# A change to a kernel

A Trainium2 kernel in raw Bass. Each change is traced through the code before it is run; then its result is given, and at the end why.

## The inputs

From the reference program:

~~~python
D_MODEL = 2048
BATCH = 1
SEQ = 256
DEPTH = 1
F32 = jnp.float32
CHUNK = 64
N_META = 16
N_MIXERS = 3
CONV_WIDTH = 31
MLA_HEADS = D_MODEL // 128
MLA_Q_LORA = D_MODEL // 4
MLA_KV_LORA = D_MODEL // 8
MLA_NOPE = 128
MLA_ROPE = 64
MLA_V = 128
ROPE_THETA = 10000.0
Q_BLOCK = 128
HGRN_HEAD_DIM = 128
HGRN_HEADS = D_MODEL // HGRN_HEAD_DIM
HGRN_BLOCK = 16
N_EXPERTS = 32
N_GROUPS = 4
EXPERTS_PER_GROUP = N_EXPERTS // N_GROUPS
TOP_K = 2
EXPERT_FF = D_MODEL // 4
MOE_BLOCK = 256
DEEPNORM_ALPHA = (2 * DEPTH) ** 0.25
DEEPNORM_BETA = (8 * DEPTH) ** -0.25
N_CONV_LAYERS = len(range(0, DEPTH, N_MIXERS))
N_MLA_LAYERS = len(range(1, DEPTH, N_MIXERS))
N_HGRN_LAYERS = len(range(2, DEPTH, N_MIXERS))
LN_EPS = 1e-5
RMS_EPS = 1e-6
kernel_name = 'hybrid_chunk_causal_conv_mla_hgrn2_moe'
~~~

The reference program's inputs, by name, type and shape:

~~~text
x: float32 [1, 256, 2048]
meta_tokens: float32 [16, 2048]
ln_mix_g: float32 [1, 2048]
ln_mix_b: float32 [1, 2048]
ln_ffn_g: float32 [1, 2048]
ln_ffn_b: float32 [1, 2048]
conv_pw1_w: float32 [1, 2048, 4096]
conv_pw1_b: float32 [1, 4096]
conv_dw_w: float32 [1, 31, 2048]
conv_dw_b: float32 [1, 2048]
conv_ln_g: float32 [1, 2048]
conv_ln_b: float32 [1, 2048]
conv_pw2_w: float32 [1, 2048, 2048]
conv_pw2_b: float32 [1, 2048]
mla_wdq: float32 [0, 2048, 512]
mla_q_norm_g: float32 [0, 512]
mla_wuq: float32 [0, 512, 3072]
mla_wdkv: float32 [0, 2048, 320]
mla_kv_norm_g: float32 [0, 256]
mla_wukv: float32 [0, 256, 4096]
mla_wo: float32 [0, 2048, 2048]
hgrn_w_in: float32 [0, 2048, 8192]
hgrn_lb_logits: float32 [1, 2048]
hgrn_norm_g: float32 [0, 128]
hgrn_wo: float32 [0, 2048, 2048]
router_w: float32 [2048, 32]
router_b: float32 [32]
moe_w_gate: float32 [1, 32, 2048, 512]
moe_w_up: float32 [1, 32, 2048, 512]
moe_w_down: float32 [1, 32, 512, 2048]
~~~

## The kernel

This version passes the check below. Parts that the changes do not touch are left out, as marked.

~~~python
import concourse.bass as bass
from concourse import mybir
from concourse.bass import ds
from contextlib import ExitStack
D = 2048
SEQ = 256
META = 16
LEN = META + SEQ
TAPS = 31
E = 32
GROUPS = 4
PER = E // GROUPS
FF = 512
P = 128
KT = D // P
TT = SEQ // P
SLOTS = 64
BLOCKS = SEQ // SLOTS
ALPHA = 2.0 ** 0.25
LN_EPS = 1e-5
PAD = TAPS - 1 - META
PAR = 5 + TAPS
RING = 12
RAW = 4
PARTS = 4
W1_CHUNKS = 2 * KT
W_CHUNKS = W1_CHUNKS + KT
QUAD = 4
QUADS = E // QUAD
PW2_LEAD = 2
MID_QUAD = 4
N_CONSTS = 9
BEGUN = 2
SUMMED = 4
DVE_TAPS = TAPS - BEGUN - SUMMED
WARM = 30
PIECES = (4, 2)
WARM_PIECE = 8
AFTER_LOGITS = 24
TERMS = 17
PAIR_OF = (0, 1, 2, 1)
TILE_OPS = DVE_TAPS + 3
SHIFT_TILES = 4
SHIFTED = ((0, 4),)
SQUARED = ((4, 8), (8, 12), (12, 14), (14, 15), (0, 4), (15, 16))
NORMED = ((0, 1), (1, 2), (2, 4), (4, 8), (8, 12), (12, 16))
def build(nc, xT_in, x_in, par_in, w1, w2, b2, ln1_g, ln1_b, ln2_g, ln2_b, rw_in, rb_in, wg, wu, wd, out):
    f32, bf16, u32, i32 = mybir.dt.float32, mybir.dt.bfloat16, mybir.dt.uint32, mybir.dt.int32
    f32r = mybir.dt.float32r
    ALU, ACT, AX = mybir.AluOpType, mybir.ActivationFunctionType, mybir.AxisListType
    ctx = ExitStack()
    with ctx:
        def sb(name, shape, dt=f32):
            return ctx.enter_context(nc.sbuf_tensor(name, shape, dt))
        def sem(name):
            return ctx.enter_context(nc.semaphore(name))
        def under(name, shape):
            with nc.sbuf_tensor(name, shape, f32r) as tensor:
                return tensor
        with nc.sbuf_tensor("ring_r", [P, RING, 2048], f32r) as ring_r, \
                nc.sbuf_tensor("xT_r", [P, KT, LEN], f32r) as xT_r:
# ... lines 62 to 73 left out
        gain_bias_r = under("gain_bias_r", [P, 2, D])
        b2_rows = gain_bias_r[0:2, 1, :]
        ln_parts = gain_bias_r[:, 0, 0:4 * KT].rearrange("p (w a k) -> p w a k", w=2, a=2)
        h_lo_all = sb("h_lo_all", [P, 2, D])
        gain, bias = (conv[:, 8 * a:8 * a + 8, :].rearrange("p k t -> p (k t)") for a in range(2))
        gain_cols, bias_cols = sb("gain_cols", [P, KT]), sb("bias_cols", [P, KT])
        gain_k, bias_k = sb("gain_k", [P, KT]), sb("bias_k", [P, KT])
        row_sums = sb("row_sums", [P, 2, E])
        offset = sb("offset", [P, TT, E])
        par = sb("par", [P, KT * PAR])
        glu_sig = sb("glu_sig", [P, 2, LEN])
        u = sb("u", [P, 2, PAD + LEN])
        terms_r = under("terms_r", [P, TERMS, SEQ])
        terms = sb("terms", [P, TERMS, SEQ])
        mean_sb, rstd_c, var_c, newton = (terms[:, m, :] for m in range(TERMS - 4, TERMS))
        total_c, shift = terms[:, TERMS - 6, :], terms[:, TERMS - 5, :]
        minus_half = sb("minus_half", [P, TT])
        ones = sb("ones", [P, P])
        mean_w = sb("mean_w", [P, P])
        ident = sb("ident", [P, P])
        ident_alpha = sb("ident_alpha", [P, P])
        b2_cols = sb("b2_cols", [P, KT])
        b2_parts = sb("b2_parts", [P, 2, KT], f32r)
        ones_r = sb("ones_r", [64, P], f32r)
        before = sb("before", [P, P], bf16)
        ones_b = sb("ones_b", [P, P], bf16)
        rw = sb("rw", [P, KT * E])
        logit_parts = glu_sig[:, 0, 0:SEQ]
        norm_tmp = glu_sig[:, 1, 0:TT]
        rb = sb("rb", [P, E])
        stats = sb("stats", [P, TT, 4, 6])
# ... lines 105 to 132 left out
        def by_k(t, g):
            return h[:, t, g * 1024:(g + 1) * 1024].rearrange("p (n c) -> p c n", c=8)
# ... lines 135 to 143 left out
        ps = ctx.enter_context(nc.psum_tensor("ps", [P, 8, 512], f32))
        def running(j):
            bank = 7 - j % 2
            return ps[:, bank, 0:SEQ], ps[:, bank, SEQ:2 * SEQ]
        def products_of(j):
            return terms[:, SUMMED * (j % 2):SUMMED * (j % 2) + SUMMED, :]
# ... lines 150 to 158 left out
        ps_shift, ps_mean, ps_var = ps[:, 5, 0:SEQ], ps[:, 5, 0:SEQ], ps[:, 4, 0:SEQ]
        ps_end = ps[:, 4:6, :]
        ps_gain = ps[:, 0:3, :]
        SCALED_BANK = (6, 7, 3, 4)
        ROWS_BANK = (6, 2)
        ROWS_AT = (0, 32)
# ... lines 165 to 172 left out
        w_first_hi, w_first_lo = ([sem(f"{n}{c}_pieces") for c in range(2)] for n in ("w_hi", "w_lo"))
# ... lines 174 to 178 left out
        w_hi = sem("w_hi")
# ... lines 180 to 182 left out
        s_hi_s, s_lo_s = sem("s_hi_s"), sem("s_lo_s")
        glu_s = sem("glu_s")
        made = sem("made")
        begun = sem("begun")
        taps = sem("taps")
        pool_terms = sem("pool_terms")
        pooled = sem("pooled")
        sums = sem("sums")
        kept = sem("kept")
        ones_r_s = sem("ones_r_s")
        b2_hi, b2_lo, b2_rows_s = sem("b2_hi"), sem("b2_lo"), sem("b2_rows_in")
        shift_ps, shifted = sem("shift_ps"), sem("shifted")
        centred = sem("centred")
        squared = sem("squared")
        var_in = sem("var_in")
        root = sem("root")
        var_ready = sem("var_ready")
        root_made = sem("root_made")
        pool_steps = sem("pool_steps")
        scaled = sem("scaled")
        silu_c = sem("silu_c")
        pw2 = sem("pw2")
        step = sem("step")
        cols_s = sem("cols_in")
        scaled_rw = sem("scaled_rw")
        rows_sum_in, sums_ps, sums_sb = sem("rows_sum_in"), sem("sums_ps"), sem("sums_sb")
        raw_0, raw_1 = sem("raw_0"), sem("raw_1")
        rows_ps = sem("rows_ps")
        ln_hi, ln_lo, ln_rows_s = sem("ln_hi"), sem("ln_lo"), sem("ln_rows_in")
        normed = sem("normed")
        hT_ps = sem("hT_ps")
# ... lines 214 to 245 left out
        def wait(eng, s, value):
            if isinstance(value, int) and value <= 0:
                return
            eng.wait_ge(s, value)
        w1_v = w1.rearrange("(p k) n -> p k n", k=KT)
        DVE_LOWS = (1,)
        def piece(c, q):
            size = KT // PIECES[c]
            return slice(q * size, (q + 1) * size)
        def by_rows(chunk):
            return chunk.rearrange("p (k n) -> p k n", k=KT)
        def first_rounded(eng, c, q):
            if q < PIECES[c] - 1:
                eng.wait_ge(w_first_hi[c], q + 1)
            else:
                eng.wait_ge(w_hi, c + 1)
        def low_made(eng, n):
            if isinstance(n, int) and n <= max(DVE_LOWS):
                if n in DVE_LOWS:
                    eng.wait_ge(w_lo_dve, DVE_LOWS.index(n) + 1)
                else:
                    eng.wait_ge(w_lo, n + 1 - sum(m < n for m in DVE_LOWS))
            else:
                eng.wait_ge(w_lo, n + 1 - len(DVE_LOWS))
        def raw_slot(n):
            return n % RAW
        def hi_slot(n):
            return RAW + 2 * (n % PARTS)
        def lo_slot(n):
            return RAW + 2 * (n % PARTS) + 1
# ... lines 276 to 278 left out
        LOADS = [("gate", 0, 0), ("up", 0, 2), ("gate", 1, 4), ("up", 1, 6), ("down", 0, 8), ("down", 1, 10)]
        def landed_before(s):
            return W_CHUNKS // RAW if s < RAW else 0
        def chunk_used(eng, s, items):
            if not (isinstance(items, int) and items <= 0):
                eng.wait_ge(freed[s], items)
        def last_use(kind, s):
            return s // 4 * 4 + 3 if kind != "down" else s + 1
        def in_halves(n):
            return isinstance(n, int) and n == 1
        def normed_in(k):
            return [a <= k < b for a, b in NORMED].index(True)
        def in_advance(n):
            return isinstance(n, int) and n == 2
        def n_is_first(n):
            return isinstance(n, int) and n == 0
        UP_END, DOWN_END = 7, 11
        def expert_of(m):
            return m % E
        def block_of(m):
            return m // E
        def load_quads(eng):
            eng.wait_ge(pairs_s, 1)
            return eng.value_load(quads_i[0:1, 0:1], min_val=QUADS, max_val=BLOCKS * QUADS)
        def load_last(eng):
            return eng.value_load(quads_i[0:1, 1:2], min_val=QUADS - 1, max_val=BLOCKS * QUADS - 1)
        def load_late(eng):
            return eng.value_load(quads_i[0:1, 3:4], min_val=MID_QUAD, max_val=(BLOCKS - 1) * QUADS + MID_QUAD)
        def load_late_adds(eng):
            return eng.value_load(quads_i[0:1, 4:5], min_val=16 * MID_QUAD - 8,
                                  max_val=16 * ((BLOCKS - 1) * QUADS + MID_QUAD) - 8)
        def load_last_adds(eng):
            return eng.value_load(quads_i[0:1, 2:3], min_val=16 * (QUADS - 1) - 8, max_val=16 * (BLOCKS * QUADS - 1) - 8)
        @block.sync
        def _(sp):
            def first_pieces(c, col, xT_v):
                for q in range(PIECES[c]):
                    ks = piece(c, q)
                    if c == 0:
                        sp.dma_start(xT[:, ks, :], xT_v[:, ks, :]).then_inc(xT_in_s[q], 16)
                    landed = w_first_in[c][q] if q < PIECES[c] - 1 else arrived[raw_slot(c)]
                    sp.dma_start(by_rows(ring[:, raw_slot(c), :])[:, ks, :], w1_v[:, ks, ds(col, P)]
                                 ).then_inc(landed, 16)
# ... lines 322 to 334 left out
            def pw2_chunk(k):
                n = W1_CHUNKS + k
                low_made(sp, n - RAW)
                sp.dma_start(ring[:, raw_slot(n), :], w2[k * P:(k + 1) * P, :]).then_inc(arrived[raw_slot(n)], 16)
# ... lines 339 to 342 left out
            for dst, src in ((gain_cols, ln1_g), (bias_cols, ln1_b)):
                sp.dma_start(dst[:, :], src.rearrange("o (k p) -> p (o k)", p=P),
                             allow_slow_non_contiguous=True).then_inc(cols_s, 16)
            for dst, src in ((gain_k, ln1_g), (bias_k, ln1_b)):
                sp.dma_start(dst[:, :].rearrange("p (g c) -> p g c", g=2),
# ... lines 348 to 354 left out
            for k in range(RAW):
                pw2_chunk(k)
            sp.wait_ge(w_used, W1_CHUNKS)
            sp.dma_start(h[:, :, :], x_in.rearrange("(t p) d -> p t d", p=P)).then_inc(x_s, 16)
            for k in range(RAW, KT - 1):
# ... lines 360 to 411 left out
            def quad(i):
                for q in range(QUAD):
                    expert_chunks(QUAD * i + q, expert_of(QUAD * i + q), q)
# ... lines 415 to 436 left out
        def _(pool):
            n_marks = [0]
            def mark(ins):
                n_marks[0] += 1
                ins.then_inc(marks, 1)
                pool.wait_ge(marks, n_marks[0])
            def const(ins):
                ins.then_inc(consts, 1)
# ... lines 445 to 462 left out
            def low(n, c):
                pool.wait_ge(w_hi, n + 1)
                nc.gpsimd.tensor_tensor(ring_r[:, lo_slot(c), :], ring[:, raw_slot(c), :],
                                        ring_r[:, hi_slot(c), :].bitcast(f32), ALU.subtract).then_inc(w_lo, 1)
            def pool_sum(tile, j):
                part = products_of(j)
                last = isinstance(tile, int) and tile == KT - 1
                pool.wait_ge(pool_terms, tile + 1)
                nc.gpsimd.tensor_tensor(part[:, 0:2, :], part[:, 0:2, :], part[:, 2:4, :], ALU.add
                                        ).then_inc(pool_steps, 1)
                pool.wait_ge(pool_steps, tile + 1)
                nc.gpsimd.tensor_tensor(part[:, 0, :], part[:, 0, :], part[:, 1, :], ALU.add
                                        ).then_inc(pool_steps if last else pooled, 1)
                if last:
                    pool.wait_ge(pool_steps, KT + 1)
                    nc.gpsimd.tensor_tensor(part[:, 0, :], part[:, 0, :], shift, ALU.subtract).then_inc(pooled, 1)
            def low_pass(i, tiles=4):
                for j in range(tiles):
                    low(8 * i + 2 * j + PARTS, 2 * j % 4)
                    low(8 * i + 2 * j + 1 + PARTS, (2 * j + 1) % 4)
                    pool_sum(4 * i + j, j)
            def shift_tiles(a, b):
                pool.wait_ge(kept, b)
                pool.wait_ge(shifted, 1)
                part = conv[:, a:b, :]
                nc.gpsimd.tensor_tensor(part, part, shift.rearrange("p (o t) -> p o t", o=1)
                                        .broadcast_to([P, b - a, SEQ]), ALU.subtract).then_inc(centred, 1)
            def inverse_root(count, dst, var):
                pool.wait_ge(var_ready, count)
                nc.gpsimd.tensor_tensor(dst, var, minus_half[:, 0:dst.shape[1]], ALU.pow).then_inc(root_made, 1)
            for q in range(PIECES[0]):
                first_rounded(pool, 0, q)
                hi, lo, raw = (by_rows(a)[:, piece(0, q), :] for a in (
                    ring_r[:, hi_slot(0), :], ring_r[:, lo_slot(0), :], ring[:, raw_slot(0), :]))
                nc.gpsimd.tensor_tensor(lo, raw, hi.bitcast(f32), ALU.subtract
                                        ).then_inc(w_lo if q == PIECES[0] - 1 else w_first_lo[0], 1)
            for n in range(1, PARTS):
                if n not in DVE_LOWS:
                    low(n, n)
            pool.wait_ge(b2_hi, 1)
            nc.gpsimd.tensor_tensor(b2_parts[:, 1, :], b2_cols[:, :], b2_parts[:, 0, :].bitcast(f32),
                                    ALU.subtract).then_inc(b2_lo, 1)
            with pool.Fori(0, KT // 4 - 1) as i:
                low_pass(i)
            low_pass(KT // 4 - 1, tiles=3)
            for a, b in SHIFTED:
                shift_tiles(a, b)
            pool_sum(KT - 1, 3)
            for n in range(W1_CHUNKS + 2, W_CHUNKS):
                low(n, n % 4)
            for t in range(TT):
                inverse_root(1 + t, rstd[:, t:t + 1], mv[:, t, 1:2])
            pool.wait_ge(primed, 1)
            for n in range(4):
                t, g = n % 2, n // 2
                part = slice(8 * g, 8 * g + 8)
                pool.wait_ge(h_hi_s, n + 1)
                nc.gpsimd.tensor_tensor(h_lo[:, t, part, :], by_k(t, g), h_hi[:, t, part, :].bitcast(f32),
                                        ALU.subtract).then_inc(h_lo_s, 1)
            inverse_root(1 + TT, rstd[:, :], mv[:, :, 1])
            pool.wait_ge(bias2_s, 16)
            for c in range(4):
                cols = slice(c * 512, (c + 1) * 512)
                pool.wait_ge(scaled_r, c + 1)
                nc.gpsimd.tensor_tensor(result[:, 1, cols], result[:, 1, cols], bias[:, cols], ALU.add
                                        ).then_inc(out_pool, 1)
        @block.scalar
        def _(act):
            def preload(func):
                act.preload_act_table(func)
            def high(n, c):
                act.wait_ge(arrived[raw_slot(c)], 16 * (n - c) // RAW + 16 * (c // RAW) + 16)
                wait(act, w_used, n - PARTS + 1)
                nc.scalar.activation(ring_r[:, hi_slot(c), :], ring[:, raw_slot(c), :], ACT.Copy
                                     ).then_inc(w_hi, 1)
            preload(ACT.Sigmoid)
            for c in range(2):
                for q in range(PIECES[c]):
                    ks, last = piece(c, q), q == PIECES[c] - 1
                    if c == 0:
                        act.wait_ge(xT_in_s[q], 16)
                        nc.scalar.activation(x_hi[:, ks, :], xT[:, ks, :], ACT.Copy).then_inc(x_hi_s, 1)
                    act.wait_ge(arrived[raw_slot(c)] if last else w_first_in[c][q], 16)
                    nc.scalar.activation(by_rows(ring_r[:, hi_slot(c), :])[:, ks, :],
                                         by_rows(ring[:, raw_slot(c), :])[:, ks, :], ACT.Copy
                                         ).then_inc(w_hi if last else w_first_hi[c], 1)
            for n in range(2, PARTS):
                high(n, n)
            act.wait_ge(b2_s, 16)
            nc.scalar.activation(b2_parts[:, 0, :], b2_cols[:, :], ACT.Copy).then_inc(b2_hi, 1)
            act.wait_ge(par_s, 16)
            def gates_of(i):
                for j in range(4):
# ... lines 556 to 559 left out
                    def gate():
                        act.wait_ge(w_used, 2 * tile + 2)
                        wait(act, made, tile - 1)
                        nc.scalar.activation(glu_sig[:, j % 2, :], ps[:, 2 * PAIR_OF[j] + 1, 0:LEN], ACT.Sigmoid,
                                             bias=par[:, ds(at + 1, 1)]).then_inc(glu_s, 1)
# ... lines 565 to 569 left out
                    else:
                        high(2 * tile + PARTS, 2 * j + PARTS)
                        gate()
                        if isinstance(i, int) and tile == SHIFT_TILES + 1:
                            act.wait_ge(shift_ps, 1)
                            nc.scalar.activation(shift, ps_shift, ACT.Copy, scale=KT / SHIFT_TILES).then_inc(shifted, 1)
                    if not last and not first:
                        high(2 * tile + 1 + PARTS, 2 * j + 1 + PARTS)
# ... lines 578 to 598 left out
            def keep_before(i, j):
                tile = 4 * i + j - 1
                act.wait_ge(taps, tile * TILE_OPS + TILE_OPS)
                nc.scalar.activation(conv[:, ds(tile, 1), :].rearrange("p o t -> p (o t)"),
                                     running((j + 3) % 4)[1], ACT.Copy).then_inc(kept, 1)
            gates_of(0)
            act.wait_ge(consts, N_CONSTS)
            nc.scalar.activation(ones_r[:, :], ones[0:64, :], ACT.Copy).then_inc(ones_r_s, 1)
            gates_of(1)
            with act.Fori(2, KT // 4 - 1) as i:
                gates_of(i)
            gates_of(KT // 4 - 1)
            for c, (a, b) in enumerate(SQUARED):
                if (a, b) in SHIFTED:
                    act.wait_ge(centred, SHIFTED.index((a, b)) + 1)
                else:
                    act.wait_ge(taps, (b - 1) * TILE_OPS + DVE_TAPS + (3 if b < KT else 2))
                nc.scalar.activation(squares[:, a:b, :], conv[:, a:b, :], ACT.Square).then_inc(squared, 1)
                if c == 2:
                    high(W1_CHUNKS + 3, 3)
            preload(ACT.Sqrt)
            act.wait_ge(var_in, 1)
            nc.scalar.activation(rstd_c, var_c, ACT.Sqrt).then_inc(root, 1)
            preload(ACT.Silu)
            for k in range(KT):
                if k == NORMED[-1][0]:
                    high(W1_CHUNKS + PARTS, PARTS)
                act.wait_ge(scaled, normed_in(k) + 1)
                nc.scalar.activation(conv[:, k, :], conv[:, k, :], ACT.Silu,
                                     scale=par[:, k * PAR + 3:k * PAR + 4],
                                     bias=par[:, k * PAR + 4:k * PAR + 5]).then_inc(silu_c, 1)
            act.wait_ge(cols_s, 64)
            for w, cols in enumerate((gain_k, bias_k)):
                nc.scalar.activation(ln_parts[:, w, 0, :], cols[:, :], ACT.Copy).then_inc(ln_hi, 1)
            for n in range(W1_CHUNKS + PARTS + 1, W_CHUNKS):
                high(n, n)
            preload(ACT.Sigmoid)
            for n in range(4, 4 * TT):
# ... lines 637 to 642 left out
            for n in range(4):
                t, half = n // 2, n % 2
                act.wait_ge(hT_ps, n + 1)
                nc.scalar.activation(hT[:, 8 * half:8 * half + 8, t * P:(t + 1) * P],
                                     ps[:, 4 * t + 2 * half:4 * t + 2 * half + 2, :]
                                     .rearrange("p b (k c) -> p (b k) c", c=P), ACT.Copy).then_inc(hT_sb, 1)
            act.wait_ge(logits, 1)
            nc.scalar.activation(logit_parts[:, 0:P], ps[:, 0, 0:P], ACT.Copy).then_inc(logit_sb, 1)
            def high_rows(n):
                t, g = n % 2, n // 2
                act.wait_ge(normed, t + 1)
                nc.scalar.activation(h_hi[:, t, 8 * g:8 * g + 8, :], by_k(t, g), ACT.Copy).then_inc(h_hi_s, 1)
            high_rows(0)
            act.wait_ge(logit_sum, 1)
# ... lines 657 to 661 left out
            def copy_x(i):
                chunk_used(act, UP_END, QUAD * i)
                for b in range(8):
                    act.wait_ge(x_ps, 8 * i + b + 1)
                    for k in (2 * b, 2 * b + 1):
                        ins = nc.scalar.activation(xgT[:, k, :, :].rearrange("p i s -> p (i s)"),
                                                   ps_x[:, b % 2, k % 2 * 256:(k % 2 + 1) * 256], ACT.Identity,
                                                   scale=gain_k[:, k:k + 1], bias=bias_k[:, k:k + 1])
                    ins.then_inc(x_sb, 1)
# ... lines 671 to 710 left out
            act.wait_ge(end_y[1], 3)
            nc.scalar.activation(ps_gain[:, 2, :], gain[:, 2 * 512:3 * 512], ACT.Copy).then_inc(gain_ps, 1)
            act.wait_ge(rstd_2, 1)
            for c in range(4):
                act.wait_ge(centred_g, c + 1)
                part = result[:, 1, c * 512:(c + 1) * 512]
                nc.scalar.activation(part, part, ACT.Copy, scale=rstd[:, 1:2]).then_inc(scaled_r, 1)
        @block.vector
        def _(dve):
            n_step, n_root = [0], [0]
            def done(ins):
                n_step[0] += 1
                ins.then_inc(step, 1)
                dve.wait_ge(step, n_step[0])
            def inverse_root(root, var, tmp):
                tmp = tmp[:, 0:1]
                n_root[0] += 1
                dve.wait_ge(root_made, n_root[0])
                refine(root, var, tmp)
            def refine(root, var, tmp, signal=None):
                done(nc.vector.tensor_tensor(tmp, root, root, ALU.mult))
                done(nc.vector.tensor_tensor(tmp, tmp, var, ALU.mult))
                done(nc.vector.tensor_scalar(tmp, tmp, -0.5, 1.5, ALU.mult, ALU.add))
                ins = nc.vector.tensor_tensor(root, root, tmp, ALU.mult)
                if signal is None:
                    done(ins)
                else:
                    ins.then_inc(signal, 1)
# ... lines 739 to 751 left out
            def make_u(tile):
                j = tile % 4
                dve.wait_ge(glu_s, tile + 1)
                nc.vector.scalar_tensor_tensor(
                    out=u[:, tile % 2, PAD:PAD + LEN], in0=ps[:, 2 * PAIR_OF[j], 0:LEN],
                    scalar=par[:, tile * PAR:tile * PAR + 1], in1=glu_sig[:, tile % 2, :],
                    op0=ALU.add, op1=ALU.mult).then_inc(made, 1)
            def conv_tile(tile):
                at = tile * PAR
# ... lines 761 to 764 left out
                for k in range(DVE_TAPS):
                    dst = sums_ab[k % 2]
                    if k > 1:
                        dve.wait_ge(taps, count + k - 1)
                    nc.vector.scalar_tensor_tensor(out=dst, in0=u[:, tile % 2, k:k + SEQ],
                                                   scalar=par[:, at + 5 + k:at + 6 + k], in1=dst,
                                                   op0=ALU.mult, op1=ALU.add).then_inc(taps, 1)
                if tile + 1 < KT:
                    make_u(tile + 1)
                rest = products_of(tile)[:, 0, :]
                dve.wait_ge(pooled, tile + 1)
                dve.wait_ge(taps, count + DVE_TAPS)
                nc.vector.tensor_tensor(rest, sums_ab[0], rest, ALU.add).then_inc(taps, 1)
                dve.wait_ge(taps, count + DVE_TAPS + 1)
                if tile == KT - 1:
                    nc.vector.tensor_tensor(conv[:, tile, :], sums_ab[1], rest, ALU.add).then_inc(taps, 1)
                    return
                nc.vector.tensor_tensor(sums_ab[1], sums_ab[1], rest, ALU.add).then_inc(taps, 1)
                dve.wait_ge(taps, count + DVE_TAPS + 2)
                if tile >= SHIFT_TILES:
                    dve.wait_ge(shifted, 1)
                    nc.vector.tensor_tensor(conv[:, tile, :], sums_ab[1], shift, ALU.subtract).then_inc(taps, 1)
                elif tile == 0:
                    nc.vector.tensor_copy(total_c, sums_ab[1]).then_inc(taps, 1)
                else:
                    nc.vector.tensor_tensor(total_c, sums_ab[1], total_c, ALU.add).then_inc(taps, 1)
            make_u(0)
            for tile in range(KT):
                conv_tile(tile)
            def over_tiles(row, a, b):
                return row.rearrange("p (o t) -> p o t", o=1).broadcast_to([P, b - a, SEQ])
            def centre_tiles(c):
                a, b = NORMED[c]
                dve.wait_ge(centred, len(SHIFTED))
                part = conv[:, a:b, :]
                done(nc.vector.tensor_tensor(part, part, over_tiles(mean_sb, a, b), ALU.subtract))
            def scale_tiles(c):
                a, b = NORMED[c]
                part = conv[:, a:b, :]
                nc.vector.tensor_tensor(part, part, over_tiles(rstd_c, a, b), ALU.mult).then_inc(scaled, 1)
            def split_tiles(c):
                a, b = NORMED[c]
                dve.wait_ge(silu_c, b)
                nc.vector.tensor_copy(s_hi[:, a:b, :], conv[:, a:b, :]).then_inc(s_hi_s, 1)
                dve.wait_ge(s_hi_s, c + 1)
                nc.vector.tensor_tensor(s_lo[:, a:b, :], conv[:, a:b, :], s_hi[:, a:b, :].bitcast(f32),
                                        ALU.subtract).then_inc(s_lo_s, 1)
            dve.wait_ge(sums, 1)
            done(nc.vector.tensor_copy(mean_sb, ps_mean))
            done(nc.vector.tensor_tensor(newton, ps_mean, mean_sb, ALU.mult))
            dve.wait_ge(sums, 2)
            nc.vector.scalar_tensor_tensor(out=var_c, in0=ps_var, scalar=LN_EPS, in1=newton,
                                           op0=ALU.add, op1=ALU.subtract).then_inc(var_in, 1)
            for c in range(2):
                centre_tiles(c)
            dve.wait_ge(root, 1)
            done(nc.vector.reciprocal(rstd_c, rstd_c))
            refine(rstd_c, var_c, newton)
            for c in range(2):
                scale_tiles(c)
            split_tiles(0)
            for c in range(2, len(NORMED)):
                centre_tiles(c)
                scale_tiles(c)
                split_tiles(c - 1)
            split_tiles(len(NORMED) - 1)
            dve.wait_ge(rw_s, 16)
            dve.wait_ge(cols_s, 64)
            rw_k = rw[:, :].rearrange("p (k e) -> p k e", e=E)
            for cols, dst in ((bias_cols, bias_rw.rearrange("p (k e) -> p k e", e=E)), (gain_cols, rw_k)):
                nc.vector.tensor_tensor(dst, rw_k, cols[:, :].rearrange("p (k o) -> p k o", o=1)
                                        .broadcast_to([P, KT, E]), ALU.mult).then_inc(scaled_rw, 1)
            dve.wait_ge(scaled_rw, 2)
            for a, part in enumerate((bias_rw, rw[:, :])):
# ... lines 839 to 844 left out
            def norm_stats(t):
                for c in range(4 if t == 0 else 0):
                    cols = slice(c * 512, (c + 1) * 512)
                    dve.wait_ge(pw2, c + 1)
                    nc.vector.scalar_tensor_tensor(out=h[:, 0, cols], in0=h[:, 0, cols], scalar=ALPHA, in1=ps[:, c, :],
                                                   op0=ALU.mult, op1=ALU.add).then_inc(raw_0, 1)
                for c in range(4):
                    dve.wait_ge((raw_0, raw_1)[t], c + 1)
                    ins = nc.vector.bn_stats(stats[:, t, c, :], h[:, t, c * 512:(c + 1) * 512])
                done(ins)
                done(nc.vector.bn_aggr(mv[:, t, :], stats[:, t, :, :].rearrange("p c s -> p (c s)")))
                nc.vector.tensor_scalar(mv[:, t, 1:2], mv[:, t, 1:2], LN_EPS, None, ALU.add).then_inc(var_ready, 1)
            def logit_offset(t):
                inverse_root(rstd[:, t:t + 1], mv[:, t, 1:2], norm_tmp)
                done(nc.vector.tensor_scalar(offset[:, t, :], row_sums[:, 1, :], mv[:, t, 0:1], rstd[:, t:t + 1],
                                             ALU.mult, ALU.mult))
                done(nc.vector.tensor_tensor(offset[:, t, :], row_sums[:, 0, :], offset[:, t, :], ALU.subtract))
            def normalise(t):
                dve.wait_ge(hT_ps, 2 + 2 * t)
                nc.vector.tensor_scalar(h[:, t, :], h[:, t, :], mv[:, t, 0:1], rstd[:, t:t + 1],
                                        ALU.subtract, ALU.mult).then_inc(normed, 1)
            norm_stats(0)
            dve.wait_ge(sums_ps, 1)
# ... lines 868 to 925 left out
            def pick_slots(i, rank=rank):
                wait(dve, x_ps, 8 * i)
                wait(dve, weighted, i)
                nc.vector.tensor_tensor(
                    pick[:, :, :, :],
                    slot_no[:, ds(block_of(QUAD * i), 1), :].rearrange("p (o i) s -> p o i s", o=1)
                    .broadcast_to([P, TT, QUAD, SLOTS]),
                    rank[:, :, ds(expert_of(QUAD * i), QUAD)].rearrange("p t (i o) -> p t i o", o=1)
                    .broadcast_to([P, TT, QUAD, SLOTS]), ALU.is_equal).then_inc(picked_s, 1)
# ... lines 935 to 967 left out
            def add_rows(adds, banks, skip_last=False):
                for k in banks:
                    if skip_last and k % 4 == 3:
                        continue
                    dve.wait_ge(add_ps, adds + k + 1)
                    part = h[:, k // 4, k % 4 * 512:(k % 4 + 1) * 512]
                    nc.vector.tensor_tensor(part, part, ps_add[:, k % 2, :], ALU.add).then_inc(added, 1)
            def scale_rows(half):
                dve.wait_ge(rows_ps, half + 1)
                part = h[:, :, half * 1024:(half + 1) * 1024]
                gain_1, bias_1 = (ps[:, bank:bank + 2, :].rearrange("p (o b) n -> p o (b n)", o=1)
                                  .broadcast_to([P, TT, 1024]) for bank in ROWS_BANK)
                nc.vector.scalar_tensor_tensor(out=part, in0=part, scalar=ALPHA, in1=gain_1,
                                               op0=ALU.mult, op1=ALU.mult).then_inc(total_0, 1)
                dve.wait_ge(total_0, 2 * half + 1)
                nc.vector.scalar_tensor_tensor(out=part, in0=bias_1, scalar=ALPHA, in1=part,
                                               op0=ALU.mult, op1=ALU.add).then_inc(total_0, 1)
                dve.wait_ge(total_0, 2 * half + 2)
# ... lines 986 to 1042 left out
            def end_rows(c):
                dve.wait_ge(end_ps, c + 1)
                nc.vector.tensor_copy(y[SLOTS:P, c * 512 + 256:(c + 1) * 512], ps_y[SLOTS:P, c % 2, 0:256]
                                      ).then_inc(end_y[1], 1)
            def end_add(c):
                cols = slice(c * 512, (c + 1) * 512)
                for t in range(TT):
                    dve.wait_ge(add_ps, adds + 2 * c + t + 1)
                    if c < 3:
                        nc.vector.tensor_tensor(h[:, t, cols], h[:, t, cols], ps_add[:, t, :], ALU.add
                                                ).then_inc(added, 1)
                for t in range(TT):
                    if c < 3:
                        dve.wait_ge(added, adds - 2 + 2 * c + t + 1)
                    ins = nc.vector.bn_stats(stats[:, t, c, :], h[:, t, cols] if c < 3 else ps_end[:, t, :])
                return ins
# ... lines 1059 to 1070 left out
            def centre(t, c):
                cols = slice(c * 512, (c + 1) * 512)
                src, by = (h[:, t, cols], ps_gain[:, c, :]) if c < 3 else (ps_end[:, t, :], gain[:, cols])
                return nc.vector.scalar_tensor_tensor(
                    out=ps[:, SCALED_BANK[c], :] if t == 0 else result[:, 1, cols], in0=src,
                    scalar=mv[:, t, 0:1], in1=by, op0=ALU.subtract, op1=ALU.mult)
# ... lines 1077 to 1087 left out
            for c in range(5):
                if c < 4:
                    centre(0, c).then_inc(centred_0, 1)
                if c > 0:
                    cols = slice((c - 1) * 512, c * 512)
                    dve.wait_ge(centred_0, c)
                    nc.vector.scalar_tensor_tensor(out=result[:, 0, cols], in0=ps[:, SCALED_BANK[c - 1], :],
                                                   scalar=rstd[:, 0:1], in1=bias[:, cols],
                                                   op0=ALU.mult, op1=ALU.add).then_inc(out_dve, 1)
        @block.tensor
        def _(pe):
            def pw1_piece(c, q, part):
# ... lines 1100 to 1112 left out
                return mm
            def pw1_part(n, c, bank, part, ks):
                w_part, x_part = ((0, x_hi), (0, x_lo), (1, x_hi))[part]
                w = ring_r[:, (hi_slot(c), lo_slot(c))[w_part], :].rearrange("p (k n) -> p k n", k=KT)
                if part == 0:
                    pe.wait_ge(w_hi, n + 1)
                if part == 2:
                    low_made(pe, n)
                for k in ks:
                    mm = nc.tensor.matmul(ps[:, bank, 0:LEN], w[:, k, :], x_part[:, k, :],
                                          start=(part == 0 and k == 0), stop=(part == 2 and k == KT - 1))
                return mm
            def shift_mean():
                pe.wait_ge(consts, N_CONSTS)
                pe.wait_ge(made, 3)
                pe.wait_ge(glu_s, 3)
                pe.wait_ge(taps, SHIFT_TILES * TILE_OPS)
                nc.tensor.matmul(ps_shift, mean_w[:, :], total_c, start=True, stop=True).then_inc(shift_ps, 1)
            def pw1_pass(i, begin=0, shift_at=None):
                for c in range(begin, 8):
# ... lines 1133 to 1160 left out
            with pe.Fori(2, KT // 4) as i:
                pw1_pass(i)
            def prime_bias(bank):
                nc.tensor.matmul(ps[:, bank, :], ones_r[0:2, :], b2_rows[:, bank % 4 * 512:(bank % 4 + 1) * 512],
                                 start=True, stop=False)
            def prime_x(bank):
                return nc.tensor.matmul(ps[:, bank, :], ident_alpha[:, :],
                                        h[:, bank // 4, bank % 4 * 512:(bank % 4 + 1) * 512], start=False, stop=False)
            def squares_part(c):
                pe.wait_ge(squared, c + 1)
                for k in range(*SQUARED[c]):
                    mm = nc.tensor.matmul(ps_var, mean_w[:, :], squares[:, k, :], start=(k == SQUARED[0][0]),
                                          stop=(k == KT - 1))
                return mm
            def mean_part(k):
                pe.wait_ge(taps, k * TILE_OPS + DVE_TAPS + (3 if k < KT - 1 else 2))
                return nc.tensor.matmul(ps_mean, mean_w[:, :], conv[:, k, :], start=(k == SHIFT_TILES),
                                        stop=(k == KT - 1))
            def keep_warm(bank, count):
                slot = hi_slot(W1_CHUNKS)
                pe.wait_ge(w_hi, W1_CHUNKS + 1)
                for _ in range(count):
                    nc.tensor.matmul(ps[:, bank, :], ring_r[:, slot, 0:P], ring_r[:, slot, 0:512], start=True, stop=True)
            pe.wait_ge(consts, N_CONSTS)
            pe.wait_ge(made, KT - 1)
            pe.wait_ge(b2_rows_s, 32)
            pe.wait_ge(ones_r_s, 1)
            for bank in range(2):
                prime_bias(bank)
            for k in range(SHIFT_TILES, KT - 1):
                mean_part(k)
            pe.wait_ge(made, KT)
            for bank in range(2, 4):
                prime_bias(bank)
            for c in range(5):
                squares_part(c)
            pe.wait_ge(x_s, 16)
            keep_warm(7, 5)
            mean_part(KT - 1).then_inc(sums, 1)
            squares_part(5).then_inc(sums, 1)
            for bank in (7, 6):
                prime_bias(bank)
                prime_x(bank)
            pe.wait_ge(var_in, 1)
            keep_warm(4, 3)
            for bank in (4, 5):
                prime_bias(bank)
                mm = prime_x(bank)
            mm.then_inc(primed, 1)
            def pw2_part(t, k):
                n = W1_CHUNKS + k
                parts = ((s_hi, hi_slot(n)), (s_lo, hi_slot(n)), (s_hi, lo_slot(n)))
                order = [(part, nb) for nb in range(4) for part in range(3)] if k == KT - 1 \
                    else [(part, nb) for part in range(3) for nb in range(4)]
                for at, (part, nb) in enumerate(order):
                    if t == 0 and (part, nb) == (1, 0):
                        pe.wait_ge(s_lo_s, normed_in(k) + 1)
                    if t == 0 and (part, nb) == (2, 0):
                        low_made(pe, n)
                    s_part, slot = parts[part]
# ... lines 1221 to 1226 left out
            for step_k in range(KT + PW2_LEAD):
                if step_k < KT:
                    k = step_k
                    pe.wait_ge(s_hi_s, normed_in(k) + 1)
                    pe.wait_ge(w_hi, W1_CHUNKS + k + 1)
                    pw2_part(0, k)
                if step_k == KT:
                    pe.wait_ge(raw_0, 1)
                    pe.wait_ge(rows_sum_in, 2)
                    nc.tensor.matmul(ps_sums, ones[:, :], row_sums[:, :, :].rearrange("p a e -> p (a e)"),
                                     start=True, stop=True).then_inc(sums_ps, 1)
                if step_k >= PW2_LEAD:
                    k = step_k - PW2_LEAD
                    pw2_part(1, k).then_inc(w_used, 1)
            def keep_clock(count):
                for _ in range(count):
                    mm = nc.tensor.matmul(ps[:, 3, 0:P], ones[:, :], ones[:, :], start=True, stop=True)
                return mm
# ... lines 1245 to 1272 left out
            def gather(i, banks):
                pe.wait_ge(picked_s, i + 1)
                for b in banks:
                    wait(pe, x_sb, 8 * i + b - 1)
                    for kk in range(2):
                        for at, (part, t) in enumerate(((h_hi, 0), (h_hi, 1), (h_lo, 0), (h_lo, 1))):
                            mm = nc.tensor.matmul(ps_x[:, b % 2, kk * 256:(kk + 1) * 256],
                                                  part[:, t, 2 * b + kk, :],
                                                  pick[:, t, :, :].rearrange("p i s -> p (i s)"),
                                                  start=(at == 0), stop=(at == 3))
                    mm.then_inc(x_ps, 1)
            def rows_part(half):
                pe.wait_ge(ln_rows_s, 128)
                pe.wait_ge(pairs_s, 1)
                wait(pe, total_0, 2 * half)
                for at, bank in zip(ROWS_AT, ROWS_BANK):
                    for nb in range(2):
                        cols = slice(half * 1024 + nb * 512, half * 1024 + (nb + 1) * 512)
                        mm = nc.tensor.matmul(ps[:, bank + nb, :], ones_r[at:at + 2, :], rows_r[at:at + 2, cols],
                                              start=True, stop=True)
                mm.then_inc(rows_ps, 1)
            def landed(s, n):
                pe.wait_ge(arrived[s], 16 * (landed_before(s) + n) + 16)
            def combine(rows, pairs, adds, banks):
                pe.wait_ge(y_sb[0], rows)
                pe.wait_ge(y_sb[1], rows)
                pe.wait_ge(pT_sb, pairs)
                for k in banks:
                    t, cb = k // 4, k % 4
                    wait(pe, added, adds + max(k - 1, 0))
                    nc.tensor.matmul(ps_add[:, k % 2, :], pickT[:, t, :], y[:, cb * 512:(cb + 1) * 512],
                                     start=True, stop=True).then_inc(add_ps, 1)
            def combine_last(rows, pairs, adds, banks):
                pe.wait_ge(y_sb[0], rows)
# ... lines 1307 to 1317 left out
            def prime_end(adds):
                pe.wait_ge(added, adds)
                for t in range(TT):
                    nc.tensor.matmul(ps_end[:, t, :], ident[:, :], h[:, t, 3 * 512:4 * 512], start=True, stop=False)
# ... lines 1322 to 1337 left out
            def end_combine(c, adds):
                pe.wait_ge(end_y[0], c + 1)
                pe.wait_ge(end_y[1], c + 1)
                for t in range(TT):
                    if c < 3:
                        pe.wait_ge(added, adds + 2 * max(c - 1, 0) + (t + 1 if c else 0))
                    nc.tensor.matmul(ps_add[:, t, :] if c < 3 else ps_end[:, t, :], pickT[:, t, :],
                                     y[:, c * 512:(c + 1) * 512], start=(c < 3), stop=True).then_inc(add_ps, 1)
# ... lines 1346 to 1460 left out
def kernel(**inputs):
# ... lines 1462 to 1480 left out
    args = [nc.dram_tensor(n, a.shape, _mybir.dt.from_np(a.dtype), kind="ExternalInput").ap()
            for n, a in arrays.items()]
    out = nc.dram_tensor("out", (SEQ, D), _mybir.dt.float32, kind="ExternalOutput").ap()
# ... lines 1484 to 1487 left out
~~~

## The check

Each version is built for the chip and then run in the instruction-level simulator with its race detector on. The run must end, and the outputs must be finite and agree with the reference within bounds. A version can fail by a data race, a semaphore race, a deadlock, NaN or inf, wrong values, a read of memory that it has not written, or a refusal by the build. The simulator fills memory that was never written with NaN and refuses most reads of bytes that still belong to an earlier tile. The race detector takes semaphore waits and drains, with what follows from them, as order. Queue order serves between TensorE's matmuls and transposes, except in the row-tile case below; on another engine it does not order a compute instruction's write after an earlier compute instruction's read, whatever the distance. It also counts as data races, when nothing orders them, two engines on one PSUM bank and 32-partition quadrant, reads included; two matmuls from different row tiles of one tiling mode into one bank and quadrant; and two Pool instructions in which different Q7 cores both read or both write the same 16 partitions, the cores being counted from each operand's start partition. A wait on an engine's compute instruction covers its earlier compute instructions. Most reads of SBUF or PSUM bytes last written under another tensor's name are refused, padding included.

## Change 1, to the kernel above

~~~diff
--- before.py
+++ after.py
@@ -33,9 +33,9 @@
 BEGUN = 2
 SUMMED = 4
 DVE_TAPS = TAPS - BEGUN - SUMMED
-WARM = 30
+WARM = 16
 PIECES = (4, 2)
-WARM_PIECE = 8
+WARM_PIECE = 2
 AFTER_LOGITS = 24
 TERMS = 17
 PAIR_OF = (0, 1, 2, 1)
@@ -86,7 +86,7 @@
         terms_r = under("terms_r", [P, TERMS, SEQ])
         terms = sb("terms", [P, TERMS, SEQ])
         mean_sb, rstd_c, var_c, newton = (terms[:, m, :] for m in range(TERMS - 4, TERMS))
-        total_c, shift = terms[:, TERMS - 6, :], terms[:, TERMS - 5, :]
+        minus_root, total_c, shift = (terms[:, m, :] for m in range(TERMS - 7, TERMS - 4))
         minus_half = sb("minus_half", [P, TT])
         ones = sb("ones", [P, P])
         mean_w = sb("mean_w", [P, P])
@@ -195,7 +195,7 @@
         centred = sem("centred")
         squared = sem("squared")
         var_in = sem("var_in")
-        root = sem("root")
+        root, root_2 = sem("root"), sem("root_2")
         var_ready = sem("var_ready")
         root_made = sem("root_made")
         pool_steps = sem("pool_steps")
@@ -478,9 +478,13 @@
                     nc.gpsimd.tensor_tensor(part[:, 0, :], part[:, 0, :], shift, ALU.subtract).then_inc(pooled, 1)
             def low_pass(i, tiles=4):
                 for j in range(tiles):
+                    first = isinstance(i, int) and i + j == 0
+                    if first:
+                        pool_sum(0, 0)
                     low(8 * i + 2 * j + PARTS, 2 * j % 4)
                     low(8 * i + 2 * j + 1 + PARTS, (2 * j + 1) % 4)
-                    pool_sum(4 * i + j, j)
+                    if not first:
+                        pool_sum(4 * i + j, j)
             def shift_tiles(a, b):
                 pool.wait_ge(kept, b)
                 pool.wait_ge(shifted, 1)
@@ -502,7 +506,8 @@
             pool.wait_ge(b2_hi, 1)
             nc.gpsimd.tensor_tensor(b2_parts[:, 1, :], b2_cols[:, :], b2_parts[:, 0, :].bitcast(f32),
                                     ALU.subtract).then_inc(b2_lo, 1)
-            with pool.Fori(0, KT // 4 - 1) as i:
+            low_pass(0)
+            with pool.Fori(1, KT // 4 - 1) as i:
                 low_pass(i)
             low_pass(KT // 4 - 1, tiles=3)
             for a, b in SHIFTED:
@@ -616,9 +621,13 @@
                 nc.scalar.activation(squares[:, a:b, :], conv[:, a:b, :], ACT.Square).then_inc(squared, 1)
                 if c == 2:
                     high(W1_CHUNKS + 3, 3)
-            preload(ACT.Sqrt)
+                if c == len(SQUARED) - 2:
+                    preload(ACT.Abs_reciprocal_sqrt)
             act.wait_ge(var_in, 1)
-            nc.scalar.activation(rstd_c, var_c, ACT.Sqrt).then_inc(root, 1)
+            nc.scalar.activation(rstd_c, var_c, ACT.Abs_reciprocal_sqrt).then_inc(root, 1)
+            act.wait_ge(root, 1)
+            nc.scalar.activation(newton, rstd_c, ACT.Square).then_inc(root_2, 1)
+            nc.scalar.activation(minus_root, rstd_c, ACT.Copy, scale=-0.5).then_inc(root_2, 1)
             preload(ACT.Silu)
             for k in range(KT):
                 if k == NORMED[-1][0]:
@@ -817,9 +826,11 @@
                                            op0=ALU.add, op1=ALU.subtract).then_inc(var_in, 1)
             for c in range(2):
                 centre_tiles(c)
-            dve.wait_ge(root, 1)
-            done(nc.vector.reciprocal(rstd_c, rstd_c))
-            refine(rstd_c, var_c, newton)
+            dve.wait_ge(root_2, 1)
+            done(nc.vector.tensor_tensor(newton, newton, var_c, ALU.mult))
+            dve.wait_ge(root_2, 2)
+            done(nc.vector.scalar_tensor_tensor(out=rstd_c, in0=newton, scalar=-3.0, in1=minus_root,
+                                                op0=ALU.add, op1=ALU.mult))
             for c in range(2):
                 scale_tiles(c)
             split_tiles(0)
@@ -1176,11 +1187,6 @@
                 pe.wait_ge(taps, k * TILE_OPS + DVE_TAPS + (3 if k < KT - 1 else 2))
                 return nc.tensor.matmul(ps_mean, mean_w[:, :], conv[:, k, :], start=(k == SHIFT_TILES),
                                         stop=(k == KT - 1))
-            def keep_warm(bank, count):
-                slot = hi_slot(W1_CHUNKS)
-                pe.wait_ge(w_hi, W1_CHUNKS + 1)
-                for _ in range(count):
-                    nc.tensor.matmul(ps[:, bank, :], ring_r[:, slot, 0:P], ring_r[:, slot, 0:512], start=True, stop=True)
             pe.wait_ge(consts, N_CONSTS)
             pe.wait_ge(made, KT - 1)
             pe.wait_ge(b2_rows_s, 32)
@@ -1195,14 +1201,13 @@
             for c in range(5):
                 squares_part(c)
             pe.wait_ge(x_s, 16)
-            keep_warm(7, 5)
+            prime_bias(7)
+            prime_x(7)
             mean_part(KT - 1).then_inc(sums, 1)
             squares_part(5).then_inc(sums, 1)
-            for bank in (7, 6):
-                prime_bias(bank)
-                prime_x(bank)
+            prime_bias(6)
+            prime_x(6)
             pe.wait_ge(var_in, 1)
-            keep_warm(4, 3)
             for bank in (4, 5):
                 prime_bias(bank)
                 mm = prime_x(bank)
~~~

### Trace

1. The hunks, in order.
- WARM goes 30 to 16 and WARM_PIECE 8 to 2.
- `minus_root` names `terms[:, 10, :]`.
- Semaphore `root_2` is added.
- Pool tile 0 runs `pool_sum(0, 0)` before `low(4, 0)` and `low(5, 1)`, and `low_pass(0)` leaves the Fori.
- ScalarE preloads `Abs_reciprocal_sqrt` before the last square, uses it on `var_c`, then writes `newton` and `minus_root`.
- DVE replaces reciprocal and `refine` with two operations.
- TensorE drops `keep_warm` (banks 7 and 4, and a `w_hi` wait), and primes bank 7 before the last mean matmul.

2. Constants. The users of WARM and WARM_PIECE are in left-out lines. By their names they count warming matmuls, so smaller positive counts should remove work only. Nothing printed waits on their number.

3. Row indices. With TERMS = 17, `range(10, 13)` gives `minus_root` 10, `total_c` 11 and `shift` 12. The old code gave `total_c` TERMS-6 = 11 and `shift` TERMS-5 = 12, so neither moved. Rows 13 to 16 are `mean_sb`, `rstd_c`, `var_c`, `newton`. Products use `SUMMED * (j % 2)`, rows 0 to 7. Does anything else hold row 10? No printed line does. A view made in the left-out lines, or one through `terms_r`, cannot be excluded. ScalarE writes all of `minus_root` under the name `terms` before DVE reads it, so the read itself is of fresh bytes.

4. Pool reorder: can `pool_sum(0, 0)` wait for something that needs `low(4)`? It waits for `pool_terms` >= 1, the products of tile 0. These need u of tile 0: `make_u(0)` waits `glu_s` 1, and the gate waits `w_used` 2. Chunk 0's low comes from Pool's opening pieces and chunk 1's from DVE. If the products follow the gate of tile 1, that gate needs `w_used` 4, hence lows 2 and 3, which Pool issues in `range(1, PARTS)` beforehand.

5. ScalarE highs in the same stretch. `high(4)` needs raw chunk 4, whose reload requires low 0. Highs 5, 6 and 7 require lows 1, 2 and 3 and `w_used` 2, 3 and 4. None of these waits for `pool_sum`. The first high to depend on `low(4)` is chunk 8, belonging to tile 2, since raw slot 0 is reloaded only after low 4. A cycle would need tile 0's products to be issued after `high(8)`. Part of `gates_of` is left out, so this is not fully shown; products double-buffered by `j % 2` make such a delay unlikely. TensorE stopping at chunk 4 does not hold back its earlier `w_used` increments.

6. Pool counts. `pool_sum(0)` waits `pool_steps` 1 after its own first increment, then increments `pooled`. Later trips keep their order: tile 1 in `low_pass(0)`, tile 4 as first of Fori i = 1, tile 11 last of i = 2, tiles 12 to 14 from `low_pass(3, tiles=3)`, tile 15 last. `w_lo` still rises in chunk order: 4, 5, 6 and so on. `low(4, 0)` writes `lo_slot(0)` after `w_hi` 5, and `high(4)` waited `w_used` 1, so chunk 0's matmuls are done with it. The two neighbouring Pool operations, the sum and `low(4)`, touch disjoint buffers. The Fori now runs i = 1, 2, and i = 0 is emitted once.

7. ScalarE root. `var_in` >= 1 follows DVE's write of `var_c` and its read of `newton`, and a wait covers DVE's earlier instructions. Therefore ScalarE's write of `rstd_c` and later of `newton` are ordered. `act.wait_ge(root, 1)` orders both readers of `rstd_c`. No other printed engine waits on `root` now. The preload lands after c = 4, so the last Square runs with that set requested; the Trainium skill says that the compiler back end puts a load before an activation that needs one, so a missing function costs time only. Rsqrt and Reciprocal are named there for accuracy trouble; the skill does not say anything about `Abs_reciprocal_sqrt`. Its availability to the builder stays a small risk.

8. DVE end of it. `root_2` 1 means Square has finished, so `newton * var_c` reads fresh data and overwrites it after Square's write. Is `rstd_c` overwritten while Copy still reads it? `root_2` 2 comes with Copy, which precedes the overwrite. Both increments come from one strict FIFO engine, so the values 1 and 2 identify their instructions. `done` orders `newton` for the next operation and `rstd_c` for `scale_tiles`. Operands are all SBUF rows over 128 partitions, legal for DVE.

9. Value. With r the estimate and v the variance, the result is (r²v - 3)(-0.5r) = 0.5r(3 - r²v), a Newton step with the right sign. For r = 1, v = 1 it yields 1. `var_c` contains LN_EPS, so r should be finite. An estimate error of 1e-3 becomes about 1.5e-6. DVE's `n_step` is a Python counter, so three fewer `done` calls keep its own waits aligned.

10. Bank 7 primed early. `running(j)` gives bank 7 for even tiles and 6 for odd, so tile 15 still lives in bank 6 and tile 14 was the last in 7. `squares_part(3)` waits `squared` 4, and that Square over (14, 15) waited `taps` 14 * 28 + 28 = 420, DVE's last read of bank 7. The matmul therefore cannot meet DVE there. `prime_x(7)` reads `h` after `x_s` 16. `prime_bias(7)` reads `b2_rows` and `ones_r`, whose waits stand above.

11. Accumulation. `prime_bias(7)` starts the bank and `prime_x(7)` adds; the following mean and squares matmuls go to banks 5 and 4, so their zero regions leave bank 7 alone. Bank 6 is still primed after `mean_part(15)` waited `taps` 15 * 28 + 27 = 447, which covers tile 15's final read of bank 6.

12. Removed `keep_warm`. Its wait was `w_hi` >= W1_CHUNKS + 1 = 33. Priming reads no ring slot, and pw2 waits `w_hi` 33 again at k = 0 before its matmuls. Banks 4 and 5 keep `var_in` 1, after DVE's reads of `ps_var` and `ps_mean`. The warming results in banks 7 and 4 were overwritten by `start=True`, so no value depended on them.

13. Weighing. No printed line leads to a failure. The riskiest new access is DVE's overwrite of `rstd_c` beside ScalarE's Copy, closed by `dve.wait_ge(root_2, 2)`; early bank 7 is closed by the square of tile 14. Residual doubts are row 10's hidden users, the hidden part of `gates_of` (deadlock), and acceptance of the function. The forecast is a pass.

Verdict before the run: it passes the check (chance of passing: 82 in 100).

### Result

The version passed the check. It also gave the right result on a Trainium2 chip.

## Why change 1 passed

A near version failed with a data race:

~~~text
PsumBankConflict: PSUM bank conflict (core 0): Activation READ(ps) and the earlier DVE READ(ps) both use PSUM bank 5, partitions 0-31, and nothing orders them: the earlier instruction is DVE instruction #471 and engine Activation is only synchronized with DVE instructions through #470.
Prior Instruction I-2776 : DVE TensorCopy wait:S[sums]>=1 out=[dt.float32@terms_set+3328:[[4352, 128], [1, 256]]] in=[dt.float32@ps_set+2560:[[4096, 128], [1, 256]]]  update:S[step]++1
[cut]
~~~

From that version to this one:

~~~diff
--- before.py
+++ after.py
@@ -196,5 +196,5 @@
         squared = sem("squared")
         var_in = sem("var_in")
-        mean_2, root, root_2 = sem("mean_2"), sem("root"), sem("root_2")
+        root, root_2 = sem("root"), sem("root_2")
         var_ready = sem("var_ready")
         root_made = sem("root_made")
@@ -624,6 +624,4 @@
                 if c == len(SQUARED) - 2:
                     preload(ACT.Abs_reciprocal_sqrt)
-            act.wait_ge(sums, 1)
-            nc.scalar.activation(newton, ps_mean, ACT.Square).then_inc(mean_2, 1)
             act.wait_ge(var_in, 1)
             nc.scalar.activation(rstd_c, var_c, ACT.Abs_reciprocal_sqrt).then_inc(root, 1)
@@ -823,5 +821,5 @@
             dve.wait_ge(sums, 1)
             done(nc.vector.tensor_copy(mean_sb, ps_mean))
-            dve.wait_ge(mean_2, 1)
+            done(nc.vector.tensor_tensor(newton, ps_mean, mean_sb, ALU.mult))
             dve.wait_ge(sums, 2)
             nc.vector.scalar_tensor_tensor(out=var_c, in0=ps_var, scalar=LN_EPS, in1=newton,
~~~

The place most easily broken is the hand-over from the PSUM mean and variance to ScalarE. `ps_mean` is bank 5, and DVE reads it in `done(nc.vector.tensor_copy(mean_sb, ps_mean))` and again in the product that makes `newton`.

In the passing version ScalarE never reads bank 5 at this stage. It waits `act.wait_ge(var_in, 1)` and then reads only `var_c`, a row of SBUF. DVE raises `var_in` after both reads of bank 5 and its read of bank 4, and TensorE primes banks 4 and 5 behind the same wait.

The near version had ScalarE wait `sums` 1 and square `ps_mean` itself. DVE's copy waits the same `sums` 1, so nothing ordered the two reads. The message names exactly this pair: Activation READ and DVE instruction #471, the TensorCopy at offset 2560 = 5 * 512, with Activation synchronized only through #470. Moving the product to DVE, behind `done`, removes the second reader.

The deciding rule is that two engines may not use one PSUM bank and 32-partition quadrant at once, reads included. The check and the message state it, and the Trainium skill's PSUM page reports that ScalarE and VectorE reads colliding raise an error and mostly return wrong data on trn2. The near version on a chip: not run.

The later SBUF hand-over is held by `act.wait_ge(root, 1)`, `dve.wait_ge(root_2, 1)` and `dve.wait_ge(root_2, 2)`.

The trace in hindsight. The forecast was right. Steps 7, 8 and 12 decided it: `var_in` orders ScalarE and TensorE behind DVE, and `root_2` protects `rstd_c`. No step asked whether ScalarE and DVE could both read bank 5, the near version's fault.

Step 5 is false in "chunk 8, belonging to tile 2": tile 4 uses chunks 8 and 9, and only the `high` of chunk 8 is issued in tile 2's trip, since 2 * 2 + 4 = 8.

Steps 2, 3, 4 and 5 rested partly on left-out lines. The pass settles the deadlock doubt, the build's acceptance of `Abs_reciprocal_sqrt` and, for the tested inputs, its accuracy; it showed no conflict on row 10.

To carry over. When a change moves part of a PSUM reduction's follow-up between ScalarE and VectorE, list every reader of that bank and 32-partition quadrant and check that a wait or an explicit drain, or what follows from them, orders them, even if both only read; waiting on the same producer does not order two readers.
